# A change to a kernel

A Trainium2 kernel in Tile. Each change is traced through the code before it is run; then its result is given, and at the end why.

## The reference

~~~python
import jax, jax.numpy as jnp
from jax import lax
import numpy as np
D_MODEL = 1024
BATCH = 1
SEQ = 2048
DEPTH = 1
N_MIXERS = 2
MLSTM_HEADS = 4
MLSTM_DK = 128
MLSTM_DV = D_MODEL // MLSTM_HEADS
MLSTM_CHUNK = 128
QK_WIDTH = MLSTM_HEADS * MLSTM_DK
V_WIDTH = MLSTM_HEADS * MLSTM_DV
N_GATE_COLS = 4 * MLSTM_HEADS
MLSTM_IN_WIDTH = 2 * QK_WIDTH + 2 * V_WIDTH + N_GATE_COLS
FORGET_BIAS = 3.0
POOL_WINDOWS = (2, 4, 8, 16)
POOL_GROUPS = len(POOL_WINDOWS)
POOL_GROUP_WIDTH = D_MODEL // POOL_GROUPS
D_FF = 4 * D_MODEL
PLE_DIM = 256
N_MLSTM_LAYERS = (DEPTH + N_MIXERS - 1) // N_MIXERS
N_POOL_LAYERS = DEPTH // N_MIXERS
EPS = 1e-6
kernel_name = 'hybrid_mlstm_pool_encoder'
def rmsnorm(x, gain):
    x32 = x.astype(jnp.float32)
    y = x32 * lax.rsqrt(jnp.mean(jnp.square(x32), axis=-1, keepdims=True) + EPS)
    return (y * gain.astype(jnp.float32)).astype(x.dtype)
def mlstm_scan(q, k, v, i_pre, f_pre):
    B, H, S, DK = q.shape
    DV = v.shape[-1]
    L = MLSTM_CHUNK
    NC = S // L
    def chunks(t):
        return jnp.moveaxis(t.reshape((B, H, NC, L) + t.shape[3:]), 2, 0)
    qc, kc, vc = chunks(q), chunks(k), chunks(v)
    ic = chunks(i_pre)
    bc = jnp.cumsum(chunks(jax.nn.log_sigmoid(f_pre)), axis=-1)
    lower = jnp.tril(jnp.ones((L, L), dtype=bool))
    def step(carry, xs):
        C, n, m = carry
        q_, k_, v_, i_, b_ = xs
        b_last = b_[..., -1]
        log_d = jnp.where(lower, b_[..., :, None] - b_[..., None, :] + i_[..., None, :], -jnp.inf)
        log_inter = b_ + m[..., None]
        m_t = jnp.maximum(log_inter, jnp.max(log_d, axis=-1))
        d = jnp.exp(log_d - m_t[..., None])
        inter = jnp.exp(log_inter - m_t)
        s = jnp.einsum('bhtd,bhsd->bhts', q_, k_) * d
        num = jnp.einsum('bhts,bhsv->bhtv', s, v_) + inter[..., None] * jnp.einsum('bhtd,bhvd->bhtv', q_, C)
        den = jnp.sum(s, axis=-1) + inter * jnp.einsum('bhtd,bhd->bht', q_, n)
        h = num / jnp.maximum(jnp.abs(den), jnp.exp(-m_t))[..., None]
        log_w = b_last[..., None] - b_ + i_
        m_new = jnp.maximum(b_last + m, jnp.max(log_w, axis=-1))
        w = jnp.exp(log_w - m_new[..., None])
        decay = jnp.exp(b_last + m - m_new)
        C = decay[..., None, None] * C + jnp.einsum('bhsv,bhsd->bhvd', w[..., None] * v_, k_)
        n = decay[..., None] * n + jnp.einsum('bhs,bhsd->bhd', w, k_)
        return (C, n, m_new), h
    init = (jnp.zeros((B, H, DV, DK), jnp.float32),
            jnp.zeros((B, H, DK), jnp.float32),
            jnp.zeros((B, H), jnp.float32))
    _, hs = lax.scan(step, init, (qc, kc, vc, ic, bc))
    return jnp.moveaxis(hs, 0, 2).reshape(B, H, S, DV)
def mlstm_mixer(xn, w_in, b_gates, head_norm, w_out):
    B, S, _ = xn.shape
    u = xn @ w_in
    q, k, v, o, g = jnp.split(u, [QK_WIDTH, 2 * QK_WIDTH, 2 * QK_WIDTH + V_WIDTH,
                                  2 * QK_WIDTH + 2 * V_WIDTH], axis=-1)
    q = q.reshape(B, S, MLSTM_HEADS, MLSTM_DK).transpose(0, 2, 1, 3).astype(jnp.float32)
    k = (k.reshape(B, S, MLSTM_HEADS, MLSTM_DK).transpose(0, 2, 1, 3).astype(jnp.float32)
         * (MLSTM_DK ** -0.5))
    v = v.reshape(B, S, MLSTM_HEADS, MLSTM_DV).transpose(0, 2, 1, 3).astype(jnp.float32)
    g = g.reshape(B, S, 4, MLSTM_HEADS).astype(jnp.float32) + b_gates.astype(jnp.float32)
    g = g.transpose(2, 0, 3, 1)
    h_fwd = mlstm_scan(q, k, v, g[0], g[1])
    flip = lambda t: jnp.flip(t, axis=2)
    h_bwd = flip(mlstm_scan(flip(q), flip(k), flip(v), flip(g[2]), flip(g[3])))
    h = (h_fwd + h_bwd).transpose(0, 2, 1, 3)
    h = h * lax.rsqrt(jnp.mean(jnp.square(h), axis=-1, keepdims=True) + EPS)
    h = h * head_norm.astype(jnp.float32).reshape(MLSTM_HEADS, MLSTM_DV)
    h = h.reshape(B, S, V_WIDTH) * jax.nn.sigmoid(o.astype(jnp.float32))
    return h.astype(xn.dtype) @ w_out
def pool_mixer(xn, w_in, w_grp, scale, w_out):
    B, S, D = xn.shape
    u = (xn @ w_in).astype(jnp.float32)
    cs = jnp.concatenate([jnp.zeros((B, 1, D), jnp.float32), jnp.cumsum(u, axis=1)], axis=1)
    t = jnp.arange(S)
    pooled = []
    for gi, win in enumerate(POOL_WINDOWS):
        c0, c1 = gi * POOL_GROUP_WIDTH, (gi + 1) * POOL_GROUP_WIDTH
        lo = jnp.clip(t - win // 2, 0, S)
        hi = jnp.clip(t + win - win // 2, 0, S)
        csg = cs[:, :, c0:c1]
        mean = (csg[:, hi] - csg[:, lo]) / (hi - lo).astype(jnp.float32)[None, :, None]
        pooled.append(mean)
    y = jnp.concatenate(pooled, axis=-1) - u
    y = jnp.einsum('bsgc,gcd->bsgd', y.reshape(B, S, POOL_GROUPS, POOL_GROUP_WIDTH),
                   w_grp.astype(jnp.float32)).reshape(B, S, D)
    y = y * scale.astype(jnp.float32)
    return y.astype(xn.dtype) @ w_out
def sqrelu_mlp(xn, w1, w2):
    return jnp.square(jax.nn.relu(xn @ w1)) @ w2
def setup_inputs(seed: int = 0) -> dict:
    key = jax.random.key(seed)
    ks = jax.random.split(key, 24)
    def nrm(k, shape, fan_in):
        return jax.random.normal(k, shape, jnp.float32) * (fan_in ** -0.5)
    def gain(k, shape):
        return 1.0 + 0.05 * jax.random.normal(k, shape, jnp.float32)
    nA, nB = N_MLSTM_LAYERS, N_POOL_LAYERS
    gate_base = jnp.array([0.0, FORGET_BIAS, 0.0, FORGET_BIAS], jnp.float32)[None, :, None]
    return {
        'x': jax.random.normal(ks[0], (BATCH, SEQ, D_MODEL), jnp.float32),
        'p': jax.random.normal(ks[1], (DEPTH, BATCH, SEQ, PLE_DIM), jnp.float32),
        'norm_mix': gain(ks[2], (DEPTH, D_MODEL)),
        'norm_mlp': gain(ks[3], (DEPTH, D_MODEL)),
        'norm_ple': gain(ks[4], (DEPTH, D_MODEL)),
        'norm_final': gain(ks[5], (D_MODEL,)),
        'mlstm_w_in': nrm(ks[6], (nA, D_MODEL, MLSTM_IN_WIDTH), D_MODEL),
        'mlstm_b_gates': gate_base + 0.1 * jax.random.normal(ks[7], (nA, 4, MLSTM_HEADS), jnp.float32),
        'mlstm_head_norm': gain(ks[8], (nA, V_WIDTH)),
        'mlstm_w_out': nrm(ks[9], (nA, V_WIDTH, D_MODEL), V_WIDTH),
        'pool_w_in': nrm(ks[10], (nB, D_MODEL, D_MODEL), D_MODEL),
        'pool_w_grp': nrm(ks[11], (nB, POOL_GROUPS, POOL_GROUP_WIDTH, POOL_GROUP_WIDTH), POOL_GROUP_WIDTH),
        'pool_scale': gain(ks[12], (nB, D_MODEL)),
        'pool_w_out': nrm(ks[13], (nB, D_MODEL, D_MODEL), D_MODEL),
        'mlp_w1': nrm(ks[14], (DEPTH, D_MODEL, D_FF), D_MODEL),
        'mlp_w2': nrm(ks[15], (DEPTH, D_FF, D_MODEL), D_FF),
        'ple_w': nrm(ks[16], (DEPTH, PLE_DIM, D_MODEL), PLE_DIM),
        'ple_gate_w': nrm(ks[17], (DEPTH, D_MODEL, D_MODEL), D_MODEL),
        'ple_gate_b': 0.02 * jax.random.normal(ks[18], (DEPTH, D_MODEL), jnp.float32),
    }
def reference(x, p, norm_mix, norm_mlp, norm_ple, norm_final,
              mlstm_w_in, mlstm_b_gates, mlstm_head_norm, mlstm_w_out,
              pool_w_in, pool_w_grp, pool_scale, pool_w_out,
              mlp_w1, mlp_w2, ple_w, ple_gate_w, ple_gate_b):
    h = x
    for i in range(DEPTH):
        xn = rmsnorm(h, norm_mix[i])
        j = i // N_MIXERS
        if i % N_MIXERS == 0:
            mix = mlstm_mixer(xn, mlstm_w_in[j], mlstm_b_gates[j], mlstm_head_norm[j], mlstm_w_out[j])
        else:
            mix = pool_mixer(xn, pool_w_in[j], pool_w_grp[j], pool_scale[j], pool_w_out[j])
        h = h + mix
        h = h + sqrelu_mlp(rmsnorm(h, norm_mlp[i]), mlp_w1[i], mlp_w2[i])
        gate = jax.nn.sigmoid((rmsnorm(h, norm_ple[i]) @ ple_gate_w[i] + ple_gate_b[i]).astype(jnp.float32))
        h = h + (gate * (p[i] @ ple_w[i]).astype(jnp.float32)).astype(h.dtype)
    return rmsnorm(h, norm_final)
_drawn_inputs = setup_inputs
def setup_inputs(seed=0):
    import zlib
    import numpy as np
    out = dict(_drawn_inputs(seed))
    spreads = {}
    factors = {'norm_ple': 23.113, 'ple_gate_b': 57.812}
    for name, (base, spread) in spreads.items():
        noise = np.random.default_rng([zlib.crc32(name.encode()), seed]).standard_normal(out[name].shape)
        drawn = base * np.exp(spread * noise) if base else spread * noise
        out[name] = __import__('jax').numpy.asarray(drawn.astype(out[name].dtype))
    for name, factor in factors.items():
        out[name] = (out[name] * factor).astype(out[name].dtype)
    return out
~~~

## The kernel

This version passes the check below. Parts that the changes do not touch are left out, as marked.

~~~python
from contextlib import ExitStack
import concourse.bass as bass
import concourse.tile as tile
from concourse import mybir
from concourse.masks import make_identity
from concourse._compat import with_exitstack
F32 = mybir.dt.float32
F32R = mybir.dt.float32r
AF = mybir.ActivationFunctionType
ALU = mybir.AluOpType
AX = mybir.AxisListType
PSUM = bass.MemoryType.PSUM
DRAM = bass.MemoryType.DRAM
P = 128
S = 2048
D = 1024
KD = D // P
NC = S // P
H = 4
DK = 128
DV = 256
DVE = DV + 1
DVX = DV + 2
DFF = 4096
# ... lines 25 to 28 left out
QC, KC, VC, OC, GC = 0, 512, 1024, 2048, 3072
# ... lines 30 to 49 left out
):
    nc = tc.nc
    x, p, out = x[0], p[0, 0], out[0]
    w_in, w_out, w1, w2, ple_w, gate_w = (w[0] for w in (w_in, w_out, w1, w2, ple_w, gate_w))
    const = ctx.enter_context(tc.tile_pool(name="const", bufs=1))
    dram = ctx.enter_context(tc.tile_pool(name="dram", bufs=1, space=DRAM))
    psm = ctx.enter_context(tc.tile_pool(name="psm", bufs=1, space=PSUM))
    sb = ctx.enter_context(tc.tile_pool(name="sb", bufs=1))
    def ps_mm(name):
        return psm.tile([P, 512], F32, tag="mm", bufs=4, name=name)
    def ps_tr(name):
# ... lines 61 to 63 left out
    def Ht(name, shape, dt=F32):
        return sb.tile(shape, dt, tag="H", bufs=NH, name=name)
    def Ot(name, shape, dt=F32):
        return sb.tile(shape, dt, tag="O", bufs=NO, name=name)
    def St(name, shape, dt=F32):
        return sb.tile(shape, dt, tag="S", bufs=6, name=name)
    class Engine:
        def __init__(self, engine):
            self.engine, self.last, self.strict = engine, None, False
# ... lines 73 to 86 left out
    V, A, G, TE, SP = Engine(nc.vector), Engine(nc.scalar), nc.gpsimd, Engine(nc.tensor), nc.sync
# ... lines 88 to 95 left out
    def act(o_, i_, func, **kw):
        name = "sigmoid" if func == AF.Sigmoid else "exp_ln"
        if name == "exp_ln" and table["set"] != name:
            in_order(lambda: A.preload_act_table_set("natural_log_exp_and_others"))
        table["set"] = name
        in_order(lambda: A.activation(o_, i_, func, **kw))
# ... lines 102 to 107 left out
    gains = {nm: const.tile([P, KD], F32, name=f"g_{nm}") for nm in ("mix", "hn")}
    def gain_load(nm, g):
        SP.dma_start(gains[nm], g.rearrange("(k p) -> p k", p=P))
    kq_d = dram.tile([NC, P, 2, H, P], F32, name="kq_d")
    kt_d = dram.tile([NC * P, 4, P], F32, name="kt_d")
    g_d = dram.tile([NC, 16, P], F32, name="g_d")
    v_d = dram.tile([NC, P, D], F32, name="v_d")
    og_d = dram.tile([NC, P, KD, P], F32, name="og_d")
# ... lines 116 to 120 left out
    def weave(main, side):
        n, done = len(main), 0
        for i, f in enumerate(main):
            upto = -(-(i + 1) * len(side) // n)
            for g in side[done:upto]:
                g()
            done = upto
            f()
    def split(hi, lo, src, eng=None):
        A.copy(hi, src)
        (eng or V).tensor_tensor(lo, src, hi.bitcast(F32), op=ALU.subtract)
    def rstd(ss, n):
        T = lambda nm: sb.tile([P, 8], F32, tag=nm, bufs=3, name=nm)[:, :n]
# ... lines 134 to 136 left out
        act(y, y, AF.Exp, scale=-0.5)
        V.tensor_tensor(t, a, y, op=ALU.mult)
        V.tensor_tensor(t, t, y, op=ALU.mult)
        V.tensor_scalar(t, t, -0.5, 1.5, op0=ALU.mult, op1=ALU.add)
        V.tensor_tensor(y, y, t, op=ALU.mult)
        return y
    def small(nm, bufs=3):
        return sb.tile([P, 8], F32, tag=nm, bufs=bufs, name=nm)
    def mm3(ps, lh, ll, rh, rl, first, last, **kw):
        TE.matmul(ps, lh, rh, start=first, stop=False, **kw)
        TE.matmul(ps, lh, rl, start=False, stop=False, **kw)
        TE.matmul(ps, ll, rh, start=False, stop=last, **kw)
    class Weight:
# ... lines 150 to 157 stand in the diff
                SP.dma_start(self.st[..., at:at + n], src)
                at += n
        def prep(self, eng=None):
            self.hi = Ht("whi", self.shape, F32R)
            self.lo = Ht("wlo", self.shape, F32R)
            split(self.hi, self.lo, self.st, eng)
            self.st = None
    def cols_w(w, c0, n=P):
        return Weight(w[:, c0:c0 + n].rearrange("(k p) n -> p k n", p=P), [P, KD, n])
    def rows_w(w, r0):
        return Weight(w[r0:r0 + P, :], [P, D])
    class Job:
        def __init__(self, groups, weights=(), side=()):
            self.groups, self.weights, self.side = groups, list(weights), list(side)
            self.ready = False
            self.at = [[] for _ in self.groups]
    def run(jobs):
        def dma(i):
            if i < len(jobs):
                for w in jobs[i].weights:
                    w.dma()
        for i, j in enumerate(jobs):
# ... lines 180 to 187 left out
            nxt = [w.prep for w in jobs[i + 1].weights] if i + 1 < len(jobs) else []
# ... lines 189 to 194 left out
    class Prep:
        order = staticmethod(lambda z: z.rearrange("p (j t) -> p j t", j=4))
        rows = staticmethod(lambda d, t: d[t])
        def __init__(self, load, gain, raws=None):
            self.load, self.gain = load, gain
            self.raw = raws
            self.hi, self.lo, self.pair = [None] * KD, [None] * KD, []
        def dma(self):
            if self.raw is None:
                self.raw = []
                for j in range(4):
                    t = Ot("raw", [P, D])
                    SP.dma_start(t, self.load(j))
                    self.raw.append(t)
# ... lines 209 to 218 left out
        def scale(self):
# ... lines 220 to 243 left out
        def tr1(self, j):
            pts = []
            if self.hi[0] is None:
                for k in range(0, KD, 2):
                    hl = [Ht("xT", [P, 2, 512], F32R) for _ in range(2)]
# ... lines 249 to 258 left out
            for i in range(2):
                for g4 in range(2):
                    hi, lo = self.pair[g4 * 2 + i]
                    A.copy(hi[:, :, sl], pts[g4][:, i * 256:(i + 1) * 256].rearrange("p (k t) -> p k t", t=P))
                for g4 in range(2):
                    hi, lo = self.pair[g4 * 2 + i]
# ... lines 265 to 268 left out
    def shuffle(dst, m, srcs, tile_=Ht):
# ... lines 270 to 275 left out
    def shuffled(src, m, tile_=Ht):
        z = tile_("z", [P, 2, 512])
        SP.dma_start(z, src[8 * m:8 * m + 8].rearrange("(k b) i q e -> (b i) k (q e)", b=4))
        return z
# ... lines 280 to 284 left out
    class Early(Prep):
        order = staticmethod(by_tile)
        rows = staticmethod(lambda d, t: by_quad(d, t))
        def __init__(self, load, gain, name):
            super().__init__(load, gain)
            self.d = dram.tile([32, 32, 4, P], F32, name=name)
            self.z = [None] * 4
        def norm(self):
            ss = small("sse4")
            junk = Ht("junk", [P, D])
            for j in range(4):
                A.activation(junk, self.raw[j], AF.Square, scale=1.0 / 32.0, accum_out=ss[:, j:j + 1])
            r = rstd(ss[:, :4], 4)
            for j in range(4):
                V.tensor_scalar_mul(self.raw[j], self.raw[j], r[:, j:j + 1])
        def put(self, m):
            shuffle(self.d, m, [t[:, m * 256:(m + 1) * 256] for t in self.raw])
# ... lines 302 to 308 stand in the diff
            z = self.z[k // 2][:, k % 2]
            A.activation(t[:, 0], z, AF.Copy, scale=g)
            V.scalar_tensor_tensor(t[:, 1], z, g, t[:, 0].bitcast(F32), op0=ALU.mult, op1=ALU.subtract)
            self.hi[k], self.lo[k] = t[:, 0], t[:, 1]
        def early(self):
            return [self.dma, self.norm] + [lambda m=m: self.put(m) for m in range(4)]
        def gets(self):
            return [lambda m=m: self.get(m) for m in range(4)]
        def trs(self):
            return [lambda k=k: self.tr(k) for k in range(KD)]
    gcol = const.tile([P, P], F32, name="gcol")
# ... lines 320 to 325 stand in the diff
            ps = bank("psf")
            for k in range(KD):
                mm3(ps, w.hi[:, k], w.lo[:, k], pr.hi[k], pr.lo[k], k == 0, k == KD - 1)
            evac(pr.order(ps), c0)
        return f
    def as_(like, t):
        return t.rearrange("p c (q t) -> p c q t", q=4) if len(like.shape) == 4 else t
    kty = {}
    def store(c, dst, src):
        (SP if c >= 8 else G).dma_start(dst, src)
    def k_shuffle(t, h, c0):
# ... lines 337 to 347 left out
        def f(ps, c0):
            t = St("ev", [P, 4, P])
            tv = as_(ps, t)
            if qk == 0:
                A.activation(tv, ps, AF.Copy, scale=DK ** -0.5)
            else:
                V.tensor_copy(tv, ps)
            store(c0, kq_d[c0:c0 + 4, :, qk, h, :].rearrange("c p t -> p c t"), t)
            if qk == 0:
                k_shuffle(t, h, c0)
        return f
    def o_evac(j):
        def f(ps, c0):
            t = St("ev", [P, 4, P])
            act(as_(ps, t), ps, AF.Sigmoid)
            V.tensor_scalar_mul(t, t, gains["hn"][:, j:j + 1])
            store(c0, og_d[c0:c0 + 4, :, j, :].rearrange("c p t -> p c t"), t)
        return f
    def slab_job(prs, blk, col, evac, banks=(ps_mm, ps_mm)):
        w = cols_w(w_in, col)
        return Job([feat_group(w, prs[s], evac, blk * 8 + s * 4, banks[s]) for s in range(2)], [w])
    def v_groups(prs, blk, c0, n, ws, nk):
        gate = c0 + n == D
        def group(tt):
            def f():
                ps = ps_mm("psv")[:, :n + 16 * gate]
                pr = prs[tt // 4]
# ... lines 375 to 389 left out
                if gate:
                    if tt == 0:
                        gt[blk] = sb.tile([P, 8, 16], F32, tag="gt", name="gt")
# ... lines 393 to 404 left out
    def gate_rows(blk):
# ... lines 406 to 418 left out
    def gate_bias():
# ... lines 420 to 425 left out
    def gate_prep():
# ... lines 427 to 445 left out
        V.tensor_tensor(dn, dn, ru, op=ALU.mult)
        V.tensor_tensor(ln, ln, dn, op=ALU.subtract)
        lf = z(8)
        V.scalar_tensor_tensor(lf, F, 0.0, ln, op0=ALU.min, op1=ALU.subtract)
# ... lines 450 to 452 left out
        for o_, l_, n_ in zip(dirs(b), dirs(lf), dirs(ones)):
            V.tensor_tensor_scan(o_, n_, l_, 0.0, op0=ALU.mult, op1=ALU.add)
        V.tensor_tensor(g, I, b, op=ALU.subtract)
        gmax = sm[:, 2:3]
        V.tensor_reduce(gmax, g, axis=AX.X, op=ALU.max)
        rec = sb.tile([64, 3, NC + 1], F32, tag="rec", name="rec")
        V.memset(rec, 0.0)
        for d in range(2):
            rows = slice(32 * d, 32 * d + 4)
            prt = slice(64 * d, 64 * d + 64)
            bl = b[prt, P - 1:P] if d == 0 else b[prt, 0:1]
# ... lines 464 to 474 left out
        V.tensor_tensor(ml, m0, gmax, op=ALU.max)
# ... lines 476 to 494 left out
        V.tensor_tensor(em, b, M, op=ALU.add)
        act(em, em, AF.Exp, scale=-1.0)
# ... lines 497 to 503 left out
    def kt_load(c, tile_=St):
# ... lines 505 to 507 left out
    def wk_of(kt, d, c):
        wk = Ht("wk", [P, 2, H, P], F32R)
        hi, lo = wk[:, 0].rearrange("p h (a j) -> p h a j", a=4), wk[:, 1].rearrange("p h (a j) -> p h a j", a=4)
# ... lines 511 to 516 left out
    def v_load(c):
        t = Ht("vst", [P, D])
        SP.dma_start(t, v_d[c])
        return t.rearrange("p (h v) -> p h v", h=H)
    def v_split(t, eng=None, m=G):
        r = [Ht("vh", [P, H, DVX], F32R), Ht("vl", [P, H, DVX], F32R)]
        for hl in range(2):
            m.memset(r[hl][:, :, DV:DVX].bitcast(F32), 0.0)
        m.memset(r[0][:, :, DV:DV + 1].bitcast(F32), 1.0)
        split(r[0][:, :, 0:DV], r[1][:, :, 0:DV], t, eng)
        return r
# ... lines 528 to 534 stand in the diff
                V.tensor_copy(Cn[:, h, :], pu)
            else:
                V.scalar_tensor_tensor(Cn[:, h, :], C[:, h, :], dcb[:, i:i + 1], pu, op0=ALU.mult, op1=ALU.add)
        return Cn
    cbw = {}
    def bwd_steps(c):
        s = {}
        def load():
            s["kt"] = kt_load(c, Ot)
            s["v"] = v_load(c)
        def one():
            s["vx"] = v_split(s["v"], m=V)
            s["wk"] = wk_of(s["kt"], 1, c)
        def two():
            cbw["C"] = state_update(cbw.get("C"), s["wk"], s["vx"], 1, c)
            r = [Ht(nm, [P, H, DVX], F32R) for nm in ("Chi", "Clo")]
            split(r[0], r[1], cbw["C"])
# ... lines 552 to 557 stand in the diff
        def __init__(self, c):
            self.c = c
        def dma(self):
            c = self.c
            self.kq = Ht("kq", [P, 2, H, P])
            SP.dma_start(self.kq, kq_d[c])
            self.mb = Ht("mb", [P, 2, H, P])
            SP.dma_start(self.mb, nm_d[c].partition_broadcast(P))
            self.ib = Ht("ib", [P, 2, H, P])
            SP.dma_start(self.ib, in_d[c].partition_broadcast(P))
# ... lines 568 to 599 left out
        def weights(self):
# ... lines 601 to 652 left out
        def transposes(self):
# ... lines 654 to 656 left out
            for g4 in range(2):
                pt = ps_tr("pth")
# ... lines 659 to 662 left out
                V.tensor_tensor(self.og[:, ks], pt.rearrange("p (k t) -> p k t", t=P), self.og[:, ks], op=ALU.mult)
                split(self.hi[:, ks], self.lo[:, ks], self.og[:, ks], V)
        def out(self, n):
            ps = ps_mm("pso")
            sl = slice(n * 512, (n + 1) * 512)
            for k in range(KD):
                mm3(ps, self.hi[:, k], self.lo[:, k], wo[k].hi[:, sl], wo[k].lo[:, sl], k == 0, k == KD - 1)
# ... lines 670 to 751 stand in the diff
            self.q, self.p0 = q, p0
        def dma(self):
            n, p0 = self.n, self.p0
            if n > 2:
                self.r = []
                for c in range(2):
                    t = Ht("hst", [P, n, 256])
                    SP.dma_start(t, hid_d[self.q, :, c, p0:p0 + n])
                    self.r.append(t)
            else:
                t = Ht("hst", [P, 2, n, 256])
                self.r = [t[:, 0], t[:, 1]]
                SP.dma_start(t, hid_d[self.q, :, :, p0:p0 + n])
    class Right2:
        def __init__(self, p):
            self.p, self.ops = p, {}
        def dma(self):
            self.r = []
            for j in range(2):
                t = Ht("wst", [P, 2, 512])
                SP.dma_start(t, w2[(2 * self.p + j) * P:(2 * self.p + j + 1) * P, :].rearrange("p (l n) -> p l n", l=2))
                self.r.append(t)
        def preps(self):
# ... lines 775 to 784 left out
            def op(names, src):
                def f():
                    t = src()
                    hl = hi_lo(t.shape)
                    split(hl[0], hl[1], t)
                    for i, nm in enumerate(names):
                        self.ops[nm] = tuple(x[:, i] if len(names) > 1 else x for x in hl)
                return f
            return [t12, op(["B11"], lambda: self.r[0][:, 0]), t34, op(["B21", "B22"], lambda: self.r[1]),
                    op(["T1", "T2"], lambda: self.t[0]), op(["T3", "T4"], lambda: self.t[1])]
    class Rights:
        def __init__(self, pairs):
# ... lines 797 to 813 stand in the diff
            s = {}
            def load():
                s["raw"] = Ot("raw", [P, D])
                SP.dma_start(s["raw"], h1_d[t])
            def norm():
                xs, ss = Ht("xs", [P, D]), small("ss1")
                A.activation(xs, s["raw"], AF.Square, scale=1.0 / 32.0, accum_out=ss[:, 0:1])
                r = rstd(ss[:, :1], 1)
                V.scalar_tensor_tensor(xs, s["raw"], r[:, 0:1], rowc["mlp"], op0=ALU.mult, op1=ALU.mult)
                s["xs"] = xs
            def tr():
                z = Ot("zt", [P, KD, P])
# ... lines 826 to 834 left out
        def zload(self, nm):
            j, l = int(nm[1]) - 1, int(nm[2]) - 1
            for m in range(2):
                t = Ht("z", [P, 2, 512])
                k = 4 * j + 2 * m
                SP.dma_start(t, x0_d[l, k:k + 2].rearrange("k p t -> p k t"))
                self.z[nm, m] = t
# ... lines 842 to 846 left out
                    V.tensor_tensor(z[nm, m], z["B22", m], z["B12" if nm == "T3" else "T1", m], op=sub_)
                elif nm == "T1":
                    z["T1", m] = z["B12", m]
                    V.tensor_tensor(z["T1", m], z["T1", m], z["B11", m], op=sub_)
                else:
                    z["T4", m] = z["B21", m]
                    V.tensor_tensor(z["T4", m], z["T4", m], z["T2", m], op=sub_)
# ... lines 854 to 862 left out
    class Tokens1(Right1):
        rows = staticmethod(by_quad)
        def __init__(self):
            super().__init__()
            self.e = [Early_row(lambda j, s=s: h1_d[8 + s * 4 + j], None, f"mlp{s}_d") for s in range(2)]
        def at(self, nm, m, tile_=Ht):
            return shuffled(self.e[int(nm[2]) - 1].d, 2 * (int(nm[1]) - 1) + m, tile_)
        def sums(self, m):
# ... lines 871 to 874 left out
            def t():
                t3 = Ot("z", [P, 2, 512])
                G.tensor_tensor(t3, s["B22"], s["B12"], op=sub_)
                G.tensor_tensor(s["B12"], s["B12"], s["B11"], op=sub_)
                G.tensor_tensor(s["B22"], s["B22"], s["B12"], op=sub_)
                G.tensor_tensor(s["B21"], s["B21"], s["B22"], op=sub_)
                for i, x_ in enumerate((s["B12"], s["B22"], t3, s["B21"])):
                    G.dma_start(tz_d[i, m], x_)
            return [load, t]
        def zload(self, nm):
            for m in range(2):
                if nm[0] == "B":
                    self.z[nm, m] = shuffled(self.e[int(nm[2]) - 1].d, 2 * (int(nm[1]) - 1) + m, Ot)
# ... lines 888 to 914 stand in the diff
            q = blk * 4 + l * 2
            SP.dma_start(hid_d[q:q + 2, :, i, f].rearrange("q p t -> p q t"), t.rearrange("p (q t) -> p q t", q=2))
        def sq(t):
            V.scalar_tensor_tensor(t, t, 0.0, t, op0=ALU.max, op1=ALU.mult)
        def after(i, ps):
            if i in (0, 2, 3):
                e[i] = St("e", [P, 512])
                A.copy(e[i], ps)
            elif i == 6:
                t = St("e", [P, 512])
                A.activation(t, ps, AF.Relu)
# ... lines 926 to 932 left out
        left = Left1(f)
        return Job7(left, B_, 4, after, left.preps(G))
    def down_job(q, pairs, rows):
# ... lines 936 to 938 left out
        def after(i, ps):
# ... lines 940 to 952 left out
        left = Left2(q, pairs[0].p, len(pairs))
# ... lines 954 to 959 left out
    class Early_p:
        def __init__(self, t0):
            self.t0 = t0
            self.d = dram.tile([8, 32, 4, P], F32, name=f"p{t0}_d")
        def dma(self):
            self.raw = Ht("praw", [P, 4, PLE])
            if self.t0 >= NC // 2:
                SP.dma_start(self.raw, p[self.t0 * P:(self.t0 + 4) * P, :].rearrange("(j t) n -> t j n", t=P))
            else:
                for j in range(4):
                    SP.dma_start(self.raw[:, j], by_quad(p.rearrange("(c t) n -> c t n", t=P), self.t0 + j))
# ... lines 971 to 973 left out
        def get(self):
            self.z = shuffled(self.d, 0)
        def split(self):
            self.hi, self.lo = Ht("pTh", [P, 2, 512], F32R), Ht("pTl", [P, 2, 512], F32R)
            split(self.hi, self.lo, self.z)
    class Tok:
        def __init__(self, t, pt):
            self.t, self.pt = t, pt
# ... lines 982 to 1019 left out
        def fin(self):
            V.tensor_tensor(self.ss[:, 2:3], self.ss[:, 0:1], self.ss[:, 1:2], op=ALU.add)
            r = rstd(self.ss[:, 2:3], 1)
            parts = 2 if self.t == NC - 1 else 1
            for n in range(parts):
                sl = slice(n * D // parts, (n + 1) * D // parts)
                V.scalar_tensor_tensor(self.h2[:, sl], self.h2[:, sl], r[:, 0:1], rowc["nf"][:, sl], op0=ALU.mult, op1=ALU.mult)
                if self.t < NC - 2:
                    G.dma_start(ple_rows(out_t, self.t)[..., sl], self.h2[:, sl])
                else:
                    for i in range(4):
                        (SP if i < 2 else A).dma_start(ple_rows(out_t, self.t)[i, :, sl], self.h2[32 * i:32 * i + 32, sl])
    def x_tile(t):
        return x[t * P:(t + 1) * P, :]
    pa = {1: [Prep(lambda j, s=s: x_tile(8 + s * 4 + j), gains["mix"]) for s in range(2)],
          0: [Early(lambda j, s=s: x_tile(s * 4 + j), gains["mix"], f"mix{s}_d") for s in range(2)]}
    jobs = {}
# ... lines 1037 to 1042 stand in the diff
    o, q = jobs[0, "o"], jobs[0, "q"]
# ... lines 1044 to 1051 stand in the diff
    p0 = pa[1][0]
    p0.dma1(0)
    rowc["mix"] = Ht("row_mix", [P, D])
    SP.dma_start(rowc["mix"], norm_mix[0].partition_broadcast(P))
    v0.weights[0].dma()
    p0.dma1(1)
    for w in v0.weights[1:]:
        w.dma()
# ... lines 1060 to 1078 left out
    gain_load("hn", head_norm[0])
    p0.tr1(2)
    p0.norm1(3)
    p1.square(2)
    p1.square(3)
    p1.scale()
    v0g[2]()
# ... lines 1086 to 1102 stand in the diff
    bw = []
    for c in range(NC - 1, 0, -1):
        bw.append(bwd_steps(c))
    steps = [bw[0][0]]
    for i, s in enumerate(bw):
        nl = bw[i + 1][0] if i + 1 < len(bw) else (lambda: None)
        steps += [lambda s=s, nl=nl: (nl(), s[1]()), s[2]]
    o = jobs[0, "o"]
    u1g = list(u1.groups)
    u1.groups = [u1g[0], steps[0], u1g[1], lambda: gate_col("w", wcol), u1g[2], steps[1], u1g[3],
                 lambda: weave(u1g[4:], [steps[2], lambda: (gate_col("g", gcol), gate_col("em", ecol))] + steps[3:8])]
# ... lines 1114 to 1116 left out
    for at, f in zip(slots, steps[8:]):
# ... lines 1118 to 1121 left out
    def step(c, nm):
# ... lines 1123 to 1132 left out
        if n2:
            f |= {"d": n2.dma, "p": n2.pre}
        return f.get(nm, lambda: None)
    TR = (
        "D1 a0 D c0 o6a a1 o6b o7a v0 p0 S0 a2 o7b b0 c1 e0 d_ S k0 w0 a3 q0 b1 c2 p_ a4 n0 c3 e s d1 d2 sl k w a5 "
        "n1 v b2 q m d c4 a6 me b3 c5 p a7").split()
    z = ch[0]
    tr = {"o6a": o[6].groups[0], "o6b": o[6].groups[1], "o7a": o[7].groups[0], "o7b": o[7].groups[1], "D": z.dma, "D1": z.dma1, "p0": z.pre, "v0": z.split_v,
          "e0": z.exps, "S0": z.scores, "k0": z.wk_split, "w0": z.weights, "q0": z.q_split,
          "d_": ch[1].dma, "p_": ch[1].pre}
# ... lines 1143 to 1148 stand in the diff
    def row_load(nm, src):
        rowc[nm] = Ht(f"row_{nm}", [P, D])
        SP.dma_start(rowc[nm], src.partition_broadcast(P))
    XC = 6
    tp = {c: x0.steps(c - XC) for c in range(XC, XC + 8)}
    tp[XC][0] = lambda f=tp[XC][0]: (row_load("mlp", norm_mlp[0]), f())
    ORDER_1 = "n0 d1 s e T c6 S n1 d2 k w c7 q sl m v d o0 o1 me".split()
    ORDER_X = "n0 d1 s e T S p1 q n1 xt d2 k xl w sl m v d o0 o1 me xn".split()
    for c in range(1, NC - 1):
        for nm in ORDER_X if c in tp or c - 1 in tp else ORDER if c > 1 else ORDER_1:
# ... lines 1159 to 1174 left out
    for nm in TAIL:
        extra[nm]() if nm in extra else step(NC - 1, nm)()
    order = [bn for _, bn, _ in SEVEN]
    for i, nm in enumerate(order[3:]):
        u0.post[i].append(lambda nm=nm: x0.split(nm))
    u0.post[1].insert(0, lambda: x0.sums("T4"))
    u0.post[0][:0] = [lambda: l.out(0), lambda: l.out(1)]
    side = [lambda: row_load("mlp", norm_mlp[0])] + [f for e in x1.e for f in e.early()]
# ... lines 1183 to 1187 left out
    for i, nm in enumerate(order):
        lastu.post[i].append(lambda nm=nm: x1.split(nm))
# ... lines 1190 to 1204 left out
    for pr in pairs[:2]:
# ... lines 1206 to 1219 left out
    for s, fs in late.items():
# ... lines 1221 to 1254 left out
def kernel(**inputs):
# ... lines 1256 to 1260 left out
    for name in _INS:
        a = _np.ascontiguousarray(inputs[name])
        arrays[f"in_{name}"] = a
        args.append(nc.dram_tensor(f"in_{name}", a.shape, mybir.dt.from_np(a.dtype), kind="ExternalInput").ap())
# ... lines 1265 to 1269 left out
~~~

## The check

Each version is built for the chip and then run in the instruction-level simulator with its race detector on. The run must end, and the outputs must be finite and agree with the reference within bounds. A version can fail by a data race, a semaphore race, a deadlock, NaN or inf, wrong values, a read of memory that it has not written, or a refusal by the build. The simulator fills memory that was never written with NaN and refuses most reads of bytes that still belong to an earlier tile. Tile gives a tile its slot at its first write; tiles of one tag take their slots in the order in which the code first writes them, while other ready work may be reordered; a deadlock over slots is found when the kernel is built.

## Change 1, to the kernel above

~~~diff
--- before.py
+++ after.py
@@ -150,8 +150,8 @@
         def __init__(self, src, shape):
             self.srcs = src if isinstance(src, list) else [src]
             self.shape = shape
-        def dma(self):
-            self.st = Ht("wst", self.shape)
+        def dma(self, tile_=None):
+            self.st = (tile_ or Ht)("wst", self.shape)
             at = 0
             for src in self.srcs:
                 n = src.shape[-1]
@@ -302,7 +302,7 @@
             if m == 3:
                 self.raw = None
         def get(self, m):
-            self.z[m] = shuffled(self.d, m)
+            self.z[m] = shuffled(self.d, m, Ot)
         def tr(self, k):
             t = Ht("xT", [P, 2, 512], F32R)
             g = self.gain[:, k:k + 1]
@@ -320,6 +320,111 @@
     wcol = const.tile([P, P], F32, name="wcol")
     ecol = const.tile([P, P], F32, name="ecol")
     dcb = const.tile([P, P], F32, name="dcb")
+    NF = DFF // P
+    NQ = S // 256
+    SEVEN = [("A11", "B11", 0), ("A12", "B21", 2), ("S2", "T2", 0), ("S1", "T1", 1), ("S3", "T3", 0),
+             ("S4", "B22", 1), ("A22", "T4", 0)]
+    sub_, add_ = ALU.subtract, ALU.add
+    def products(A_, B_, n, after):
+        ps = [None] * 3
+        def product(i, an, bn, bk):
+            def f():
+                first = ps[bk] is None
+                if first:
+                    ps[bk] = (ps_mm, ps_mm, ps_tr)[bk]("p" + "abc"[bk])
+                for k in range(n):
+                    ah, al = A_.get(an, k)
+                    bh, bl = B_.get(bn, k)
+                    mm3(ps[bk], ah, al, bh, bl, first and k == 0, k == n - 1, skip_group_check=not first)
+                after(i, ps[bk])
+            return f
+        return [product(i, *s) for i, s in enumerate(SEVEN)]
+    def hi_lo(shape):
+        n = 1
+        for s in shape[1:]:
+            n *= s
+        if n <= 512:
+            t = Ht("op", [P, 2] + list(shape[1:]), F32R)
+            return t[:, 0], t[:, 1]
+        return Ht("op", shape, F32R), Ht("op", shape, F32R)
+    class Left:
+        def __init__(self, n):
+            self.n, self.ops = n, {}
+        def preps(self, eng, eng2=None):
+            n, eng2 = self.n, eng2 or eng
+            def alloc():
+                if n > 2:
+                    self.s = [Ht("sa", [P, 2, n, P]) for _ in range(2)]
+                else:
+                    t = Ht("sa", [P, 4, n, P])
+                    self.s = [t[:, 0:2], t[:, 2:4]]
+            def s12():
+                alloc()
+                (r1, r2), s = self.r, self.s[0]
+                eng.tensor_tensor(s[:, 0], r1[:, :, P:], r2[:, :, P:], op=add_)
+                eng.tensor_tensor(s[:, 1], s[:, 0], r1[:, :, :P], op=sub_)
+            def s34():
+                (r1, r2), s = self.r, self.s
+                eng2.tensor_tensor(s[1][:, 0], r1[:, :, :P], r1[:, :, P:], op=sub_)
+                eng2.tensor_tensor(s[1][:, 1], r2[:, :, :P], s[0][:, 1], op=sub_)
+            def op(names, src, cut):
+                def f():
+                    t = src()
+                    hl = hi_lo(t.shape)
+                    split(hl[0], hl[1], t)
+                    for i, nm in enumerate(names):
+                        self.ops[nm] = lambda k, i=i: tuple(cut(x, i, k) for x in hl)
+                return f
+            by_col = lambda x, i, k: x[:, k, i * P:(i + 1) * P]
+            by_row = lambda x, i, k: x[:, i, k]
+            return [s12, op(["A11"], lambda: self.r[0][:, :, :P], by_col),
+                    op(["A12", "A22"], lambda: self.r[1], by_col), s34,
+                    op(["S1", "S2"], lambda: self.s[0], by_row),
+                    op(["S3", "S4"], lambda: self.s[1], by_row)]
+        def get(self, nm, k):
+            return self.ops[nm](k)
+    class LeftW(Left):
+        def __init__(self, w, c0):
+            super().__init__(4)
+            self.w, self.c0 = w, c0
+        def dma(self):
+            self.r = []
+            for j in range(2):
+                t = Ot("wst", [P, 4, 256])
+                SP.dma_start(t, self.w[j * 512:j * 512 + 512, self.c0:self.c0 + 256].rearrange("(k p) n -> p k n", p=P))
+                self.r.append(t)
+    class Right1:
+        def __init__(self):
+            self.z, self.ops = {}, {}
+        def split(self, nm):
+            for m in range(2):
+                hl = hi_lo([P, 2, 512])
+                split(hl[0], hl[1], self.z[nm, m])
+                self.ops[nm, m] = hl
+        def get(self, nm, k):
+            hi, lo = self.ops[nm, k // 2]
+            return hi[:, k % 2], lo[:, k % 2]
+    class Job7:
+        def __init__(self, left, B_, n, after, prep=None):
+            self.left, self.groups = left, products(left, B_, n, after)
+            self.prep = left.preps(V) if prep is None else prep
+            self.side, self.post = [], [[] for _ in self.groups]
+    def run7(jobs):
+        def dma(i):
+            if i < len(jobs):
+                jobs[i].left.dma()
+        for i, j in enumerate(jobs):
+            if i == 0:
+                dma(1)
+            dma(i + 2)
+            nxt = jobs[i + 1].prep if i + 1 < len(jobs) else []
+            def both(g, post):
+                def f():
+                    g()
+                    for h in post:
+                        h()
+                return f
+            weave([both(g, p_) for g, p_ in zip(j.groups, j.post)], nxt + j.side)
     gt = {}
     def feat_group(w, pr, evac, c0, bank=ps_mm):
         def f():
@@ -528,7 +633,7 @@
     def state_update(C, wk, vx, d, c):
         Cn = Ht("Cn", [P, H, DVX])
         for h in range(H):
-            pu = (ps_tr if d == 1 and h % 2 else ps_mm)("pu")[:, :DVX]
+            pu = (ps_tr if (h % 2 if d == 1 else h < 2) else ps_mm)("pu")[:, :DVX]
             mm3(pu, wk[:, 0, h], wk[:, 1, h], vx[0][:, h], vx[1][:, h], True, True)
             i = d * 64 + h * NC + c
             if C is None:
@@ -552,6 +657,99 @@
             for i in range(2):
                 G.dma_start(cb_d[c - 1, :, i], r[i].bitcast(F32))
         return [load, one, two]
+    ta_d = dram.tile([4, 2, P, 2, 512], F32, name="ta_d")
+    class TokensA(Right1):
+        def __init__(self, prs):
+            super().__init__()
+            self.prs = prs
+        def parts(self, nm, k):
+            pr, k = self.prs[int(nm[2]) - 1], k + 4 * (int(nm[1]) - 1)
+            return pr.hi[k], pr.lo[k]
+        def get(self, nm, k):
+            return self.parts(nm, k) if nm[0] == "B" else super().get(nm, k)
+        def make(self, m):
+            s = {}
+            def new(nm):
+                s[nm] = Ot("z", [P, 2, 512])
+            def store(nm):
+                G.dma_start(ta_d[int(nm[1]) - 1, m], s[nm])
+            def t1():
+                new("T1")
+                for i in range(2):
+                    t, (h2, l2), (h1, l1) = s["T1"][:, i], self.parts("B12", 2 * m + i), self.parts("B11", 2 * m + i)
+                    d = St("d", [P, 512])
+                    V.tensor_tensor(t, h2.bitcast(F32), h1.bitcast(F32), op=sub_)
+                    V.tensor_tensor(d, l2.bitcast(F32), l1.bitcast(F32), op=sub_)
+                    V.tensor_tensor(t, t, d, op=add_)
+                store("T1")
+            def less(nm, a, b):
+                def f():
+                    new(nm)
+                    for i in range(2):
+                        t = s[nm][:, i]
+                        if a[0] == "T":
+                            for n_, x_ in enumerate(self.parts(b, 2 * m + i)):
+                                V.tensor_tensor(t, s[a][:, i] if n_ == 0 else t, x_.bitcast(F32), op=sub_)
+                        else:
+                            h_, l_ = self.parts(a, 2 * m + i)
+                            V.tensor_tensor(t, h_.bitcast(F32), s[b][:, i], op=sub_)
+                            V.tensor_tensor(t, t, l_.bitcast(F32), op=add_)
+                    store(nm)
+                return f
+            return [t1, less("T2", "B22", "T1"), less("T3", "T2", "B11"), less("T4", "T2", "B21")]
+        def zload(self, nm):
+            for m in range(2):
+                self.z[nm, m] = Ot("z", [P, 2, 512])
+                SP.dma_start(self.z[nm, m], ta_d[int(nm[1]) - 1, m])
+    def pair_job(B_, blk, col, finish, scale=None):
+        e = {}
+        def after(i, ps):
+            t = St("ev", [P, 512])
+            if i in (0, 2, 3, 6):
+                if scale is None:
+                    A.copy(t, ps)
+                else:
+                    A.activation(t, ps, AF.Copy, scale=scale)
+                if i < 6:
+                    e[i] = t
+                else:
+                    finish(t, 1, 0)
+            else:
+                t = e.pop({1: 0, 4: 3, 5: 2}[i])
+                if scale is None:
+                    V.tensor_tensor(t, ps, t, op=add_)
+                else:
+                    V.scalar_tensor_tensor(t, ps, scale, t, op0=ALU.mult, op1=add_)
+                finish(t, *{1: (0, 0), 4: (1, 1), 5: (0, 1)}[i])
+        left = LeftW(w_in, col)
+        return Job7(left, B_, 4, after, left.preps(G))
+    def kq_pair(B_, blk, qk, hp):
+        yy = {}
+        def finish(t, i, l):
+            h, c0 = 2 * hp + i, blk * 8 + 4 * l
+            t = t.rearrange("p (c t) -> p c t", c=4)
+            SP.dma_start(kq_d[c0:c0 + 4, :, qk, h, :].rearrange("c p t -> p c t"), t)
+            if qk:
+                return
+            if l not in yy:
+                yy[l] = [Ht("y", [P, 2, 8, 2, 32]), 0]
+            y = yy[l][0]
+            for m in range(2):
+                V.transpose(y[:, m, :, i, :], t[:, 2 * m:2 * m + 2].rearrange("p c (b i) -> p (c b) i", i=32))
+            yy[l][1] += 1
+            if yy[l][1] == 2:
+                for m in range(2):
+                    for a in range(4):
+                        G.dma_start(kt_d[(c0 + 2 * m) * P:(c0 + 2 * m + 2) * P, a, 64 * hp:64 * hp + 64].rearrange("(b i) e -> i b e", i=32),
+                                    y[32 * a:32 * a + 32, m].rearrange("i b h j -> i b (h j)"))
+        return pair_job(B_, blk, (QC if qk else KC) + hp * 256, finish, None if qk else DK ** -0.5)
+    def o_pair(B_, blk, jp):
+        def finish(t, i, l):
+            j, c0 = 2 * jp + i, blk * 8 + 4 * l
+            act(t, t, AF.Sigmoid)
+            V.tensor_scalar_mul(t, t, gains["hn"][:, j:j + 1])
+            SP.dma_start(og_d[c0:c0 + 4, :, j, :].rearrange("c p t -> p c t"), t.rearrange("p (c t) -> p c t", c=4))
+        return pair_job(B_, blk, OC + jp * 256, finish)
     wo = [rows_w(w_out, k * P) for k in range(KD)]
     class Chunk:
         Cf = Cs = None
@@ -670,82 +868,12 @@
             V.tensor_tensor(self.xt[:, sl], ps, self.xt[:, sl], op=ALU.add)
             if n == 1:
                 SP.dma_start(h1_d[self.c], self.xt)
-    NF = DFF // P
-    NQ = S // 256
-    SEVEN = [("A11", "B11", 0), ("A12", "B21", 2), ("S2", "T2", 0), ("S1", "T1", 1), ("S3", "T3", 0),
-             ("S4", "B22", 1), ("A22", "T4", 0)]
-    sub_, add_ = ALU.subtract, ALU.add
     hid_d = dram.tile([NQ, P, 2, NF // 2, 256], F32, name="hid_d")
     x0_d = dram.tile([2, KD, P, 512], F32, name="x0_d")
     tz_d = dram.tile([4, 2, P, 2, 512], F32, name="tz_d")
-    def products(A_, B_, n, after):
-        ps = [None] * 3
-        def product(i, an, bn, bk):
-            def f():
-                first = ps[bk] is None
-                if first:
-                    ps[bk] = (ps_mm, ps_mm, ps_tr)[bk]("p" + "abc"[bk])
-                for k in range(n):
-                    ah, al = A_.get(an, k)
-                    bh, bl = B_.get(bn, k)
-                    mm3(ps[bk], ah, al, bh, bl, first and k == 0, k == n - 1, skip_group_check=not first)
-                after(i, ps[bk])
-            return f
-        return [product(i, *s) for i, s in enumerate(SEVEN)]
-    def hi_lo(shape):
-        n = 1
-        for s in shape[1:]:
-            n *= s
-        if n <= 512:
-            t = Ht("op", [P, 2] + list(shape[1:]), F32R)
-            return t[:, 0], t[:, 1]
-        return Ht("op", shape, F32R), Ht("op", shape, F32R)
-    class Left:
-        def __init__(self, n):
-            self.n, self.ops = n, {}
-        def preps(self, eng, eng2=None):
-            n, eng2 = self.n, eng2 or eng
-            def alloc():
-                if n > 2:
-                    self.s = [Ht("sa", [P, 2, n, P]) for _ in range(2)]
-                else:
-                    t = Ht("sa", [P, 4, n, P])
-                    self.s = [t[:, 0:2], t[:, 2:4]]
-            def s12():
-                alloc()
-                (r1, r2), s = self.r, self.s[0]
-                eng.tensor_tensor(s[:, 0], r1[:, :, P:], r2[:, :, P:], op=add_)
-                eng.tensor_tensor(s[:, 1], s[:, 0], r1[:, :, :P], op=sub_)
-            def s34():
-                (r1, r2), s = self.r, self.s
-                eng2.tensor_tensor(s[1][:, 0], r1[:, :, :P], r1[:, :, P:], op=sub_)
-                eng2.tensor_tensor(s[1][:, 1], r2[:, :, :P], s[0][:, 1], op=sub_)
-            def op(names, src, cut):
-                def f():
-                    t = src()
-                    hl = hi_lo(t.shape)
-                    split(hl[0], hl[1], t)
-                    for i, nm in enumerate(names):
-                        self.ops[nm] = lambda k, i=i: tuple(cut(x, i, k) for x in hl)
-                return f
-            by_col = lambda x, i, k: x[:, k, i * P:(i + 1) * P]
-            by_row = lambda x, i, k: x[:, i, k]
-            return [s12, op(["A11"], lambda: self.r[0][:, :, :P], by_col),
-                    op(["A12", "A22"], lambda: self.r[1], by_col), s34,
-                    op(["S1", "S2"], lambda: self.s[0], by_row),
-                    op(["S3", "S4"], lambda: self.s[1], by_row)]
-        def get(self, nm, k):
-            return self.ops[nm](k)
-    class Left1(Left):
+    class Left1(LeftW):
         def __init__(self, f):
-            super().__init__(4)
-            self.f = f
-        def dma(self):
-            self.r = []
-            for j in range(2):
-                t = Ot("wst", [P, 4, 256])
-                SP.dma_start(t, w1[j * 512:j * 512 + 512, self.f * 256:self.f * 256 + 256].rearrange("(k p) n -> p k n", p=P))
-                self.r.append(t)
+            super().__init__(w1, f * 256)
     class Left2(Left):
         def __init__(self, q, p0, n):
             super().__init__(n)
@@ -797,17 +925,6 @@
             self.pairs = pairs
         def get(self, nm, k):
             return self.pairs[k].ops[nm]
-    class Right1:
-        def __init__(self):
-            self.z, self.ops = {}, {}
-        def split(self, nm):
-            for m in range(2):
-                hl = hi_lo([P, 2, 512])
-                split(hl[0], hl[1], self.z[nm, m])
-                self.ops[nm, m] = hl
-        def get(self, nm, k):
-            hi, lo = self.ops[nm, k // 2]
-            return hi[:, k % 2], lo[:, k % 2]
     class Tokens0(Right1):
         rows = staticmethod(lambda d, t: d[t])
         def steps(self, t):
@@ -888,27 +1005,6 @@
                 else:
                     self.z[nm, m] = Ot("z", [P, 2, 512])
                     SP.dma_start(self.z[nm, m], tz_d[int(nm[1]) - 1, m])
-    class Job7:
-        def __init__(self, left, B_, n, after, prep=None):
-            self.left, self.groups = left, products(left, B_, n, after)
-            self.prep = left.preps(V) if prep is None else prep
-            self.side, self.post = [], [[] for _ in self.groups]
-    def run7(jobs):
-        def dma(i):
-            if i < len(jobs):
-                jobs[i].left.dma()
-        for i, j in enumerate(jobs):
-            if i == 0:
-                dma(1)
-            dma(i + 2)
-            nxt = jobs[i + 1].prep if i + 1 < len(jobs) else []
-            def both(g, post):
-                def f():
-                    g()
-                    for h in post:
-                        h()
-                return f
-            weave([both(g, p_) for g, p_ in zip(j.groups, j.post)], nxt + j.side)
     def up_job(blk, B_, f):
         e = {}
         def put(t, i, l):
@@ -1037,6 +1133,8 @@
     seq = []
     for b in (1, 0):
         jobs[b, "v"] = v_jobs(pa[b], b)
+        if b == 1:
+            continue
         jobs[b, "k"] = [slab_job(pa[b], b, KC + h * P, kq_evac(0, h)) for h in range(H)]
         jobs[b, "q"] = [slab_job(pa[b], b, QC + h * P, kq_evac(1, h), (ps_mm, (ps_tr, ps_mm)[b])) for h in range(H)]
         jobs[b, "o"] = [slab_job(pa[b], b, OC + j * P, o_evac(j)) for j in range(KD)]
@@ -1044,8 +1142,11 @@
     qa = Job([j.groups[0] for j in q], [w for j in q for w in j.weights])
     qb = Job([j.groups[1] for j in q])
     fin = Job([], o[6].weights + o[7].weights)
-    seq = [j for nm in "vkqo" for j in jobs[1, nm]]
-    seq += [jobs[0, "v"][1], jobs[0, "v"][0]] + jobs[0, "k"] + o[:6] + [qa, fin]
+    xa = TokensA(pa[1])
+    kp, qp, op_ = [[f(xa, 1, *x_) for x_ in xs_] for f, xs_ in (
+        (kq_pair, [(0, 0), (0, 1)]), (kq_pair, [(1, 0), (1, 1)]), (o_pair, [(0,), (1,), (2,), (3,)]))]
+    pairs1 = kp + qp + op_
+    seq = [jobs[0, "v"][1], jobs[0, "v"][0]] + jobs[0, "k"] + o[:6] + [qa, fin]
     strict(V, A, TE)
     v0 = jobs[1, "v"][0]
     v0.ready = True
@@ -1086,17 +1187,29 @@
     p0.tr1(3)
     strict()
     v0.groups = [lambda: weave(v0g[3:4], pa[1][1].steps()[2:])] + v0g[4:]
-    jobs[1, "k"][0].side.append(lambda: gate_rows(1))
-    jobs[1, "k"][1].side.append(gate_bias)
-    for nm, pr in (("k", pa[0][0]), ("q", pa[0][1])):
+    pairs1[0].side.append(lambda: gate_rows(1))
+    pairs1[1].side.append(gate_bias)
+    for n, pr in ((0, pa[0][0]), (2, pa[0][1])):
         e = pr.early()
-        for j, f in zip(jobs[1, nm], (e[0:1], e[1:2], e[2:4], e[4:6])):
-            j.side += f
-    o = jobs[1, "o"]
-    o[5].side += pa[0][0].gets()
-    o[6].groups, o[7].groups = [o[6].groups[0], o[7].groups[0]], [o[6].groups[1], o[7].groups[1]]
-    o[6].weights, o[7].weights = o[6].weights + o[7].weights, []
-    o[7].side += pa[0][0].trs() + pa[0][1].gets()
+        pairs1[n].side += e[0:2]
+        pairs1[n + 1].side += e[2:6]
+    order = [bn for _, bn, _ in SEVEN]
+    f1, f2 = pairs1[0], pairs1[-1]
+    vj = jobs[1, "v"][1]
+    mk = [xa.make(m) for m in range(2)]
+    vj.side += [f for i in range(4) for f in (mk[0][i], mk[1][i])]
+    vj.side += [f1.left.dma, lambda: xa.zload("T2"), lambda: xa.zload("T1")] + f1.prep[:3] + [lambda: xa.split("T2")] + f1.prep[3:] + [
+        lambda: xa.split("T1")]
+    f1.post[0] += [lambda: xa.zload("T3"), lambda: xa.zload("T4")]
+    f1.post[1] += [lambda: xa.split("T3")]
+    f1.post[2] += [lambda: xa.split("T4")]
+    w0 = jobs[0, "v"][1].weights
+    pairs1[-2].side += pa[0][0].gets()
+    pairs1[-2].side += [lambda w=w: w.dma(Ot) for w in w0[:3]]
+    t0, t1 = pa[0][0].trs(), pa[0][1].gets()
+    for i, fs in enumerate(([w0[0].prep, w0[1].prep] + t0[:2], t0[2:6], t0[6:] + [w0[2].prep, lambda: w0[3].dma(Ot)], t1[:2] + [lambda: w0[4].dma(Ot)],
+                            t1[2:], [w0[3].prep], [w0[4].prep])):
+        f2.post[i] += fs
     u1, u0 = jobs[0, "v"]
     u0.groups = [lambda: weave(u0g[:4], pa[0][1].trs())] + (u0g := list(u0.groups))[4:9] + [
         lambda: gate_rows(0)] + u0g[9:10] + [gate_prep] + u0g[10:]
@@ -1143,6 +1256,9 @@
     tr |= {f"b{i}": g for i, g in enumerate(qb.groups)}
     tr |= {f"a{i}": w.dma for i, w in enumerate(wo)} | {f"c{i}": w.prep for i, w in enumerate(wo)}
     fin.groups = [tr[nm] if nm in tr else step(0, nm) for nm in TR]
+    run([v0, vj])
+    run7(pairs1)
+    jobs[0, "v"][1].ready = True
     run(seq)
     x0, x1 = Tokens0(), Tokens1()
     up = [[up_job(b, (x0, x1)[b], f) for f in range(NF // 2)] for b in range(2)]
~~~

### Trace

1. Hunks in order.
- `Weight.dma` takes a tile maker; default tag "H", optionally "O".
- `Early.get` loads its four `z` tiles into tag "O" instead of "H".
- `products`, `hi_lo`, `Left`, `Right1`, `Job7`, `run7` move up; `LeftW` generalises `Left1` (two "O" tiles of [P,4,256] per job).
- `state_update`: forward heads 0 and 1 take a `ps_tr` bank.
- New `ta_d`, `TokensA`, `pair_job`, `kq_pair`, `o_pair`: seven-product form for block 1's k, q, o; tags "O", "H", "S", banks "mm" and `ps_tr`; writes `kq_d`, `kt_d`, `og_d`.
- Old definitions removed; `Left1` becomes `LeftW(w1, f*256)`.
- Block 1 slab jobs dropped; `pairs1` built; side work re-hung; `run([v0, vj])`, `run7(pairs1)`, then `run(seq)`.

2. Names. `sub_`, `add_`, `SEVEN` now precede `TokensA`. `order` is reassigned later to the same list. `Left1` reads `w1[j*512.., f*256..]` as before, so the move changes no address.

3. Algebra of the seven products. With a=W[0:512,c0:+128], b=W[0:512,+128:], c=W[512:,:128], d=W[512:,128:]: A11=a, A12=c, A22=d, S1=b+d, S2=b+d−a, S3=a−b, S4=c−S2. Tokens Bjl: T1=B12−B11, T2=B22−T1. `less("T3","T2","B11")` gives B22−B12, matching `t3` in `Tokens1.sums`; T4 there is B21−T2. Does `less("T4","T2","B21")` match? It takes the `a[0]=="T"` branch: T4 = T2 − B21, the opposite sign to `G.tensor_tensor(s["B21"], s["B21"], s["B22"], sub_)`.

4. Which sign is needed? Bank 0 after products 0, 2, 4, 6 holds a·B11 + S2·T2 + S3·T3 + d·T4, handed over as `finish(t, 1, 0)`, which must be b·B11 + d·B21.
- S2·T2 = (b+d−a)(B22−B12+B11); S3·T3 = (a−b)(B22−B12).
- Sum of the first three: a·B11 + (b+d−a)·B11 + d(B22−B12) = b·B11 + d·(B22−B12+B11) = b·B11 + d·T2.
- The last product must add d·(B21−T2). So T4 must be B21 − T2, as in `Right1`'s `z["T4"] = z["B21"] − z["T2"]`.
- With T4 = T2 − B21 the result is b·B11 + 2d·T2 − d·B21, wrong by 2d(T2−B21), of the size of the output itself.

5. Re-check of `less`. Signature `less(nm, a, b)`, a="T2", b="B21": loop over `self.parts(b, ..)`; n_=0 writes `t = s[a] − hi`, n_=1 writes `t = t − lo`. That is T2 − B21. The else branch (`h_ − s[b] + l_`) would give B − T but is taken only for T2. `get("T4", k)` goes to `super().get`, which returns the split of the loaded value with no negation; `zload` reads `ta_d[3, m]`, the index `store` wrote. `A22` is `r[1]` columns 128:256, unsigned. If execution reaches the end, heads 1 and 3 of k and q and odd o slabs, for chunks 8 to 11, are wrong: finite, large errors.

6. The other three quadrants. i=1: e[0]=a·B11 plus bank 2 = c·B21, (0,0) correct. i=3: bank 1 = S1·T1 saved in e[3]; i=4: bank 0 = b·B11+d·T2, plus (b+d)(B12−B11) = b·B12 + d·B22, (1,1) correct. i=5: bank 1 = S1T1+S4·B22, plus e[2]=a·B11+S2·T2: B11 terms a−(b+d)+(b+d−a)=0, B12 terms (b+d)−(b+d−a)=a, B22 terms c; (0,1) correct. The scale is applied to both addends.

7. Tag "S", bufs=6, in `after`. `t = St(...)` in the else branch is rebound before any write, so it takes no slot. Per job the written tiles are e0, e2, e3 and the i=6 tile; e0 leaves at i=1, e3 at 4, e2 at 5. At most three are held by the job, and each release comes from instructions issued before the sixth later allocation. The `d` tiles in `t1` are read at once.

8. PSUM. Each job takes two "mm" tiles (bufs=4) and one `ps_tr`. Bank 0 is read at i=0 and then accumulated with `start=False`; the Trainium skill, "PSUM — Partial Sum Buffer", allows a synchronised read mid-group, and only TensorE changes the written-bits, so product 2 adds. Each tile owns a bank. The `ps_tr` depth is left out. In `state_update` each `pu` is one group with `True, True`, read by the next VectorE line.

9. DRAM hand-offs. `ta_d[0..3, m]` is stored in the first eight entries of `vj.side`; `zload("T2")`, `zload("T1")` follow in the list, T3 and T4 in `f1.post[0]`. Splits of T2 and T1 come before `run7`; T3 is split after group 1 and used in group 4; T4 after group 2, used in group 6. The `make` steps read `pa[1][1].hi`, written in `v0.groups[0]`, before `vj`. How `run` weaves `side` is partly left out.

10. k transposes. `y[:, m, :, i, :]` is [P,8,32], the input `p (c b) i` is [P,8,32]: 32×32 blocks, as the Trainium skill, "VectorE: DVE Perf Modes", describes. The input is an fp32 SBUF tile; the output is strided, and the builder's acceptance of that is not visible since `k_shuffle` is left out. Both i are written before `yy[l][1]==2` triggers the stores: l=0 gets (0,0) and (1,0), l=1 gets (1,1) and (0,1). The `kt_d` slice is 256 rows × 64 at columns 64·hp, viewed [32,8,64], matching the source [32,8,64]; hp=0,1 and a=0..3 cover all 4×128 columns. Element (token, a, h·32+j) fits `wk_of`'s `(a j)` split by shape.

11. Weights of block 0's second v job. `w0[0..4]` are loaded and prepped by hand and `ready = True` is set; `run(seq)` calls `dma(i)`, and whether `ready` suppresses it is in lines left out, as is the count of weights.

12. Slot pressure. "O" during `make`: T2 of both m stay live until T4, T1 until T2 and its store; then `f1.left` (2), zloads (2 to 8), `run7` prefetching two more jobs (4), `raw` (4), later four `z` and three `w0` tiles. "H" holds 16 xT tiles, 16 T splits, and roughly 9 operand tiles per job for two jobs plus 2 `sa` and 2 `y`; in `f2` it adds 8 xT and up to 10 weight tiles. One ordering matters: `gets()` in `pairs1[-2]` holds four "O" tiles until `t0` in `f2.post`, while `run7` at i=6 and 7 issues no further `left.dma` (index 8, 9 exceed 8 jobs), so that peak is relieved. NH and NO are left out, so no total can be formed; a build-time deadlock stays possible, not shown.

13. Weighing. The sign of T4 in step 4 is certain on every schedule and corrupts a quarter of block 1's k, q and o. The o error passes through a sigmoid and the q, k errors through a normalised ratio with a positive floor, so values should stay finite. A slot deadlock would come earlier but rests on unseen constants. The forecast is a finished run with wrong values.

Verdict before the run: it gives wrong values (chance of passing: 4 in 100).

### Result

The version gave wrong values.

~~~text
output 0 (1, 2048, 1024): relative error 2.830e-01 (under 2e-2 is asked for); farthest at (0, 1096, 363): 1.1923414468765259 for -2.0097219944000244
~~~

## Trying a fix

Step 4 of the trace found this fault: `less("T4", "T2", "B21")` stores T4 with its sign reversed. The farthest element, token 1096, lies in chunk 8, within chunks 8 to 11 that `finish(t, 1, 0)` writes; 2.830e-01 fits an error of output size.

~~~diff
--- before.py
+++ after.py
@@ -697,5 +697,5 @@
                     store(nm)
                 return f
-            return [t1, less("T2", "B22", "T1"), less("T3", "T2", "B11"), less("T4", "T2", "B21")]
+            return [t1, less("T2", "B22", "T1"), less("T3", "T2", "B11"), less("T4", "B21", "T2")]
         def zload(self, nm):
             for m in range(2):
~~~

With a="B21" and b="T2" the else branch of `less` writes the high part minus T2, then adds the low part, so T4 is B21 − T2 and bank 0 ends at b·B11 + d·B21. No tile, bank or transfer is added, and T2 is still read before release. The earlier run built and ended without a race. The remaining risk is a second numerical fault hidden by the first, such as the transposed k layout, which matches by shape. Chance of passing: 93 in 100.

The patched version passed the check.

The pass confirms that the reversed T4 was the whole failure in this check, and that no second fault lay behind it. The patched version was not run on a chip. The patch cures the fault and gives up nothing of the change. Mending the `"T"` branch of `less` instead would reverse T3, which takes the same branch rightly.

## Why change 1 failed

The rule is an identity in the code: `SEVEN` closes bank 0 with `("A22", "T4", 0)`, so T4 must supply exactly what the first three products lack, and `less` picks the sign from the order of its arguments. Before the change, block 1's k, q and o came from plain `slab_job` sums without such operands, and the MLP formed T4 in its own lines. A chip would compute the same wrong values, since the sign is fixed in the code.

The trace in hindsight. Step 4 decided it, with step 3 spotting the sign and step 5 confirming the branch and that no later negation occurs. Step 8's count of two "mm" tiles and one `ps_tr` per job holds. Two details are false, and neither touches the verdict. Step 4 credits the subtraction `z["T4", m] = z["B21", m]` less `z["T2", m]` to `Right1`, whose printed body holds only `__init__`, `split` and `get`; those lines stand in its subclass `Tokens0`. Step 12 counts roughly 9 operand tiles per job plus 2 `sa`, but `hi_lo` gives 7 (one for A11, two each for the other three calls), and 9 is the total with the 2 `sa` included. Steps 8 (`ps_tr` depth), 9 (`run`), 10 (`k_shuffle`), 11 (`ready`) and 12 (NH and NO) rested on left-out lines. The pass of the patched version settles them for this check: no slot deadlock, the strided transpose builds, and the hand-loaded weights work.

To carry over. When a seven-product matmul scheme is reused with newly written operand sums, expand each output quadrant symbolically and check the sign of every sum against the existing version, following the helper's branch for its actual argument order.
